# A change to a kernel

A Trainium2 kernel in raw Bass. Each change is traced through the code before it is run; then its result is given, and at the end why.

## The inputs

From the reference program:

~~~python
D_MODEL = 1024
BATCH = 1
SEQ = 256
DEPTH = 2
DEC_BATCH = 1
DEC_SEQ = 1024
PAST_LEN = 256
GRID_W = 64
HEAD_DIM = 64
A_HEADS = 8
A_KV_HEADS = 2
A_GROUP = A_HEADS // A_KV_HEADS
A_WIDTH = A_HEADS * HEAD_DIM
B_HEADS = 4
B_QK_DIM = 32
B_V_DIM = 64
B_WIDTH = B_HEADS * B_V_DIM
C_HEADS = 4
C_DK = 32
C_DV = 64
C_WIDTH = C_HEADS * C_DV
GATE_RANK = 16
GLA_TAU = 16.0
CHUNK = 64
D_MIX = A_WIDTH + B_WIDTH + C_WIDTH
Q_BLOCK = 128
ROPE_THETA = 10000.0
EPS = 1e-6
IN_SIZES = (A_WIDTH, A_KV_HEADS * HEAD_DIM, A_KV_HEADS * HEAD_DIM,
            B_HEADS * 2 * B_QK_DIM, B_HEADS * 2 * B_QK_DIM, B_WIDTH,
            C_HEADS * C_DK, C_HEADS * C_DK, C_WIDTH, 2 * GATE_RANK, D_MIX)
IN_WIDTH = sum(IN_SIZES)
kernel_name = 'hybrid_diffusion_parallel_heads_step'
~~~

The reference program's inputs, by name, type and shape:

~~~text
x_prompt: float32 [1, 256, 1024]
x_sample: float32 [1, 1024, 1024]
c: float32 [1, 1024]
cache_a_k: float32 [1, 2, 2, 256, 64]
cache_a_v: float32 [1, 2, 2, 256, 64]
cache_b_k: float32 [1, 2, 4, 256, 64]
cache_b_v: float32 [1, 2, 4, 256, 64]
state_c_fwd: float32 [1, 2, 4, 32, 64]
state_c_bwd: float32 [1, 2, 4, 32, 64]
c_ctx: float32 [1024]
w_mod: float32 [2, 1024, 3072]
b_mod: float32 [2, 3072]
g_pre: float32 [2, 1024]
g_post: float32 [2, 1024]
w_in: float32 [2, 1024, 3104]
w_out: float32 [2, 1024, 1024]
a_q_gain: float32 [2, 64]
a_k_gain: float32 [2, 64]
b_lambda_q1: float32 [2, 32]
b_lambda_k1: float32 [2, 32]
b_lambda_q2: float32 [2, 32]
b_lambda_k2: float32 [2, 32]
b_out_gain: float32 [2, 64]
c_gate_w_fwd: float32 [2, 16, 128]
c_gate_b_fwd: float32 [2, 128]
c_gate_w_bwd: float32 [2, 16, 128]
c_gate_b_bwd: float32 [2, 128]
c_out_gain: float32 [2, 64]
~~~

## The kernel

This version passes the check below. Parts that the changes do not touch are left out, as marked.

~~~python
from contextlib import ExitStack
import concourse.bass as bass
from concourse import mybir
F32 = mybir.dt.float32
F32R = mybir.dt.float32r
ACT = mybir.ActivationFunctionType
ALU = mybir.AluOpType
AX_X = mybir.AxisListType.X
P = 128
D_MODEL = 1024
DEPTH = 2
SEQ, DEC_SEQ, PAST = 256, 1024, 256
GRID_W = 64
HEAD_DIM = 64
A_HEADS, A_KV = 8, 2
B_HEADS, B_QK, B_V = 4, 32, 64
C_HEADS, C_DK, C_DV = 4, 32, 64
RANK, TAU = 16, 16.0
EPS = 1e-6
ROPE_THETA = 10000.0
KD = D_MODEL // P
TS = DEC_SEQ // P
TP = SEQ // P
T = TS + TP
TOK = T * P
NB = 512
Z_COLS = 3 * NB
# ... lines 28 to 30 left out
IN_WIDTH = U_COL0 + D_MODEL
BLOCKS = [("z", 2 * NB, NB), ("z", 0, NB), ("z", NB, NB), ("c", C_COL0, NB),
          ("u", U_COL0, NB), ("u", U_COL0 + NB, NB), ("lr", LR_COL0, P)]
Z_BLOCKS = 3
RING = 12
STAGES = 4
def tile_rows(t):
    return slice(t * P, (t + 1) * P)
class Chain:
    def __init__(self, eng, sem):
        self.eng, self.sem, self.n = eng, sem, 0
    def __call__(self, ins):
        self.n += 1
        ins.then_inc(self.sem, 1)
        self.eng.wait_ge(self.sem, self.n)
class ProjectionFront:
    def __init__(self, nc, ctx, l, io, per, s):
        self.l, self.io, self.per, self.s = l, io, per, s
        self.stage = ctx.enter_context(nc.sbuf_tensor("w_stage", [P, STAGES, NB], F32))
        self.xs = ctx.enter_context(nc.sbuf_tensor("x_tiles", [P, 2, D_MODEL], F32))
        self.xn = ctx.enter_context(nc.sbuf_tensor("x_normed", [P, D_MODEL], F32))
        self.ss = ctx.enter_context(nc.sbuf_tensor("x_stats", [P, 3, T], F32))
        self.tp = [ctx.enter_context(nc.psum_tensor(f"h_tr{i}", [P, KD, P], F32)) for i in range(2)]
    def load_x(self, sp, t):
        s, io = self.s, self.io
        if t >= 2:
            sp.wait_ge(s["p_xn"], t - 1)
        new, old, r = ((io["y_sample"], io["x_sample"], t * P) if t < TS
                       else (io["y_prompt"], io["x_prompt"], (t - TS) * P))
        with sp.If(self.l < 1):
            sp.dma_start(self.xs[:, t % 2, :], old[r:r + P, :]).then_inc(s[f"p_x{t % 2}"], 16)
        with sp.Else():
            sp.dma_start(self.xs[:, t % 2, :], new[r:r + P, :]).then_inc(s[f"p_x{t % 2}"], 16)
    def load_w(self, sp, first, end):
        s = self.s
        for n in range(first, min(end, KD * len(BLOCKS))):
            (_, c0, cols), k = BLOCKS[n // KD], n % KD
            if n >= STAGES:
                sp.wait_ge(s["p_wlo"], n - STAGES + 1)
            sp.dma_start(self.stage[:, n % STAGES, 0:cols],
                         self.io["w_in"][bass.ds(self.l, 1), k * P:(k + 1) * P, c0:c0 + cols].rearrange("a p n -> (a p) n")
                         ).then_inc(s[f"p_w{n % STAGES}"], 16)
    def square(self, act, t):
        s, ss = self.s, self.ss
        act.wait_ge(s[f"p_x{t % 2}"], 16 * (t // 2 + 1))
        if t:
            act.wait_ge(s["p_turned"], t)
        act.activation(self.xn[:, :], self.xs[:, t % 2, :], ACT.Square, accum_out=ss[:, 0, t:t + 1]).then_inc(s["p_sq"], 1)
        act.wait_ge(s["p_sq"], t + 1)
        act.activation(ss[:, 1, t:t + 1], ss[:, 0, t:t + 1], ACT.Sqrt, bias=self.per["eps"][:, :],
                       scale=1.0 / D_MODEL).then_inc(s["p_std"], 1)
    def norm_x(self, dve, t):
        s, ss = self.s, self.ss
        dve.wait_ge(s["p_std"], t + 1)
        dve.reciprocal(ss[:, 2, t:t + 1], ss[:, 1, t:t + 1]).then_inc(s["p_rstd"], 1)
        dve.wait_ge(s["p_rstd"], t + 1)
        dve.tensor_scalar(self.xn[:, :], self.xs[:, t % 2, :], ss[:, 2, t:t + 1], None, ALU.mult).then_inc(s["p_xn"], 1)
    def turn(self, pe, t):
        s = self.s
        pe.wait_ge(s["p_xn"], t + 1)
        if t >= 2:
            pe.wait_ge(s["p_h32"], t - 1)
        for k in range(KD):
            mm = pe.transpose(self.tp[t % 2][:, k, :], self.xn[:, k * P:(k + 1) * P], self.per["ident"][:, :])
        mm.then_inc(s["p_turned"], 1)
def modulation_block(nc, l, io, per, f, s):
    NT = 3 * KD
    PARTS = 3
    HEAD = 2 * D_MODEL
    with ExitStack() as ctx:
        def sb(name, shape, dt=F32):
            return ctx.enter_context(nc.sbuf_tensor(name, shape, dt))
# ... lines 103 to 112 left out
        acc = [ctx.enter_context(nc.psum_tensor(f"mod_acc{i}", [P, NB], F32)) for i in range(PARTS)]
        tr = ctx.enter_context(nc.psum_tensor("mod_tr", [P, NB], F32))
# ... lines 115 to 117 left out
        def layer(ap):
            return ap[bass.ds(l, 1)]
        @block.sync
        def _(sp):
            def load_w(k, c0, c1):
                sp.dma_start(w[:, k, c0:c1], io["w_mod"][bass.ds(l, 1), k * P:(k + 1) * P, c0:c1].rearrange("a p n -> (a p) n")
                             ).then_inc(s[f"m_w{k}" if c0 == 0 else f"m_g{k}"], 16)
            load_w(0, 0, HEAD)
            f.load_x(sp, 0)
            for k in range(1, KD):
                load_w(k, 0, HEAD)
            f.load_x(sp, 1)
            for k in range(KD):
                load_w(k, HEAD, 3 * D_MODEL)
            f.load_w(sp, 0, STAGES)
        @block.tensor
        def _(pe):
            def products(pair, first, end):
                for k in (2 * pair, 2 * pair + 1):
                    pe.wait_ge(s[f"m_w{k}" if first == 0 else f"m_g{k}"], 16)
                for a in range(first, end):
                    for c in range(2):
                        for r in range(2):
                            x = 32 * (2 * c + r)
                            n0 = (2 * a + c) * NB
                            mm = pe.matmul(acc[a][x:x + 32, :], cond[:, 2 * pair + r, :], w[:, 2 * pair + r, n0:n0 + NB],
                                           start=(pair == 0), stop=(pair == KD // 2 - 1), tile_position=(0, x))
                    if pair == KD // 2 - 1:
                        mm.then_inc(s["m_used"], 1)
            def turn(a):
                pe.wait_ge(s["m_evac"], a + 1)
                for m in range(NB // P):
                    mm = pe.matmul(cols[a][:, m, :, :].rearrange("p c g -> p (c g)"), parts[:, a, m * P:(m + 1) * P], per["sel"][:, :],
                                   start=True, stop=True)
                mm.then_inc(s["m_turned"], 1)
# ... lines 153 to 166 left out
        def _(act):
            C = C_HEADS * C_DK
# ... lines 169 to 193 left out
        def _(dve):
            do = Chain(dve, s["m_dve"])
            def both(ap, n):
                return ap.unsqueeze(1).broadcast_to([P, 2, n])
            def add_bias(out, a):
                for g in range(2):
                    do(dve.tensor_tensor(out[:, g, :].rearrange("p (c m) -> p c m", c=2), cols[a][:, :, :, g].rearrange("p m c -> p c m"),
                                         bcols[:, a * KD:(a + 1) * KD].rearrange("p (c m) -> p c m", c=2), ALU.add))
# ... lines 202 to 206 left out
            do(dve.tensor_tensor(prod[:, :, :], lams[:, 0:4:2, :], lams[:, 1:4:2, :], ALU.mult))
            dve.tensor_reduce(dots[:, :], prod[:, :, :], AX_X, ALU.add).then_inc(s["m_dot"], 2)
            dve.wait_ge(s["m_exp"], 1)
            do(dve.tensor_tensor(per["neg_lam"][:, :], dots[:, 1:2], dots[:, 0:1], ALU.subtract))
# ... lines 211 to 223 left out
def projection_block(nc, l, io, per, f, s):
    with ExitStack() as ctx:
        def sb(name, shape, dt=F32):
            return ctx.enter_context(nc.sbuf_tensor(name, shape, dt))
# ... lines 228 to 237 left out
        zp = [ctx.enter_context(nc.psum_tensor(f"z_acc{i}", [P, NB], F32)) for i in range(4)]
        block = ctx.enter_context(nc.Block())
        Zs, Us = io["Zs"], io["Us"]
        NW = KD * len(BLOCKS)
        def group(t):
            return 0 if t < TS else 1
# ... lines 244 to 255 left out
        U_BLOCK = [kind for kind, _, _ in BLOCKS].index("u")
        U_USE0 = first_use[U_BLOCK]
        def new_stores(slot, i):
            return sum(2 for j in range(slot, i, 3) if j % T >= TS and BLOCKS[j // T][1] > 0)
        def tok_block(tb):
            return slice(tb * NB, min((tb + 1) * NB, TOK))
        def free_ring(eng, n):
            b, k = divmod(n - RING, KD)
            if k < KD - 1:
                eng.wait_ge(s["p_wfree"], b * (KD - 1) + k + 1)
            else:
                eng.wait_ge(s["p_acc"], last_use[b] + 1)
# ... lines 268 to 282 left out
            def store_u(i):
                b, what, j = uses[i]
                q = Z_BLOCKS * T + i - U_USE0
                tb = tok_block(j)
                sp.wait_ge(s["p_ev"], i + 1)
                r0 = BLOCKS[b][1] - U_COL0 + int(what[1]) * P
                sp.dma_start(Us[r0:r0 + P, tb], zo[:, q % 3, 0:tb.stop - tb.start]).then_inc(s[f"p_out{q % 3}"], 16)
# ... lines 290 to 345 left out
            def hi_h(t):
                act.wait_ge(s["p_h32"], t + 1)
                act.copy(h_hi[:, :, tile_rows(t)], h32[:, :, :]).then_inc(s["p_hhi"], 1)
            def hi_w(n):
                cols = BLOCKS[n // KD][2]
                act.wait_ge(s[f"p_w{n % STAGES}"], 16 * (n // STAGES + 1))
                if n >= RING:
                    free_ring(act, n)
                act.copy(w_hi[:, n % RING, 0:cols], stage[:, n % STAGES, 0:cols]).then_inc(s["p_whi"], 1)
# ... lines 355 to 379 left out
            def head_std(i):
                if BLOCKS[i // T][1] > NB:
                    return
                heads = A_HEADS if BLOCKS[i // T][1] == 0 else A_KV
                n = i - T + 1
                act.wait_ge(s["p_hss"], n)
                act.activation(hst[:, i % 2, 1, 0:heads], hst[:, i % 2, 0, 0:heads], ACT.Sqrt, bias=per["eps"][:, :],
                               scale=1.0 / HEAD_DIM).then_inc(s["p_hstd"], 1)
# ... lines 388 to 410 left out
        def _(pool):
            for n in range(NW):
                cols = BLOCKS[n // KD][2]
                pool.wait_ge(s["p_whi"], n + 1)
                pool.tensor_tensor(w_lo[:, n % RING, 0:cols], stage[:, n % STAGES, 0:cols],
                                   w_hi[:, n % RING, 0:cols].bitcast(F32), ALU.subtract).then_inc(s["p_wlo"], 1)
        @block.vector
        def _(dve):
            do = Chain(dve, s["p_dve"])
            def affine(t):
                g = group(t)
                dve.wait_ge(s["p_turned"], t + 1)
                if t:
                    dve.wait_ge(s["p_h"], t)
                for k in range(KD):
                    ins = dve.tensor_scalar(h32[:, k, :], tp[t % 2][:, k, :], per["h_scale"][:, g, k:k + 1],
                                            per["h_shift"][:, g, k:k + 1], ALU.mult, ALU.add)
                ins.then_inc(s["p_h32"], 1)
            def lo_h(t):
                dve.wait_ge(s["p_hhi"], t + 1)
                dve.tensor_tensor(h_lo[:, :, tile_rows(t)], h32[:, :, :], h_hi[:, :, tile_rows(t)].bitcast(F32),
                                  ALU.subtract).then_inc(s["p_h"], 1)
            def heads_view(ap, heads):
                return ap.rearrange("p (h d) -> p h d", h=heads)
# ... lines 435 to 448 left out
            def head_sums(i):
                c0 = BLOCKS[i // T][1]
                if c0 > NB:
                    return
                heads = A_HEADS if c0 == 0 else A_KV
                dve.wait_ge(s["p_ev"], i + 1)
                w = heads * HEAD_DIM
                dve.tensor_reduce(hst[:, i % 2, 0, 0:heads], heads_view(tm[:, 0, 0:w], heads), AX_X,
                                  ALU.add).then_inc(s["p_hss"], 1)
            def finish_tile(i):
                b, t = divmod(i, T)
# ... lines 460 to 509 left out
CHUNK = 64
NC_S, NC_P = DEC_SEQ // CHUNK, SEQ // CHUNK
S_SLOTS = NC_S + 1 + NC_P + 1
def gla_block(nc, l, io, per, mid, att, s):
    CD, CV = C_HEADS * C_DK, C_HEADS * C_DV
    with ExitStack() as ctx:
        def sb(name, shape, dt=F32):
            return ctx.enter_context(nc.sbuf_tensor(name, shape, dt))
        def ps(name):
            return ctx.enter_context(nc.psum_tensor(name, [P, NB], F32))
# ... lines 520 to 537 left out
        oc = mid["oc"]
        def slot0(t):
            return 0 if t < TS else NC_S + 1
        def step_of(d, t, c):
            n = 2 * (t if t < TS else t - TS) + c
            chunks = NC_S if t < TS else NC_P
            return n if d == 0 else chunks - 1 - n
        backward = list(range(T - 1, TS - 1, -1)) + list(range(TS - 1, -1, -1))
        @block.sync
        def _(sp):
# ... lines 548 to 559 left out
            for d, name in enumerate(("new_state_c_fwd", "new_state_c_bwd")):
                for h in range(C_HEADS):
                    sp.dma_start(io[name][bass.ds(l, 1), h, :, :].rearrange("a x y -> (a x) y"),
                                 st[h * C_DK:(h + 1) * C_DK, d, S_SLOTS - 1, h * C_DV:(h + 1) * C_DV]).then_inc(s["g_new"], 16)
            sp.wait_ge(s["g_new"], 16 * 2 * C_HEADS)
        @block.tensor
        def _(pe):
# ... lines 567 to 575 left out
            def running_sums(t):
                if t == 2:
                    pe.wait_ge(s["g_gate"], 2)
                if t >= 2:
                    pe.wait_ge(s["g_exp"], t - 1)
                for d in range(2):
                    mm = pe.matmul(cum_ps[t % 2][:, d * P:(d + 1) * P], gate[:, t, d * CD:(d + 1) * CD], per["tri"][:, d, :],
                                   start=True, stop=True)
                mm.then_inc(s["g_cum"], 1)
# ... lines 585 to 634 left out
        def _(pool):
            def blockdiag(t):
                b = t % 2
                pool.wait_ge(s["g_qt"], t + 1)
                if t >= 2:
                    pool.wait_ge(s["g_at"], 2 * t - 2)
                for d in range(2):
                    ins = pool.tensor_tensor(qbd[:, b, d, :, :], qt[:, t, d, :].unsqueeze(1).broadcast_to([P, C_HEADS, P]),
                                             per["bdmask"][:, :].unsqueeze(2).broadcast_to([P, C_HEADS, P]), ALU.mult)
                ins.then_inc(s["g_qbd"], 1)
            pool.wait_ge(s["a_ones"], 4)
            split(pool, s, per, att, "A", 0, 0)
# ... lines 647 to 650 left out
        def _(act):
# ... lines 652 to 663 left out
            def exps(t):
# ... lines 665 to 674 left out
                for d in range(2):
                    for c in range(2):
                        cols = slice(c * CHUNK, (c + 1) * CHUNK)
                        ins = act.activation(ex[:, b, 2, d, cols], cum[:, d, cols], ACT.Exp, scale=-1.0 / TAU,
                                             bias=lc[:, b, d, c:c + 1])
                ins.then_inc(s["g_exp"], 1)
            exps(0)
            for t in range(T):
# ... lines 683 to 692 left out
        def _(dve):
# ... lines 694 to 709 left out
            def both(ap):
                return ap.unsqueeze(1).broadcast_to([P, 2, P])
            def scale_qk(t):
                b = t % 2
                dve.wait_ge(s["g_exp"], t + 1)
                if t >= 2:
                    dve.wait_ge(s["g_at"], 2 * t - 2)
                q, k = both(per["cqT"][:, tile_rows(t)]), both(per["ckT"][:, tile_rows(t)])
                dve.scalar_tensor_tensor(out=qt[:, t, :, :], in0=q, scalar=float(C_DK) ** -0.5, in1=ex[:, b, 0, :, :],
                                         op0=ALU.mult, op1=ALU.mult).then_inc(s["g_qt"], 1)
                dve.tensor_tensor(kt[:, b, 0, :, :], k, ex[:, b, 1, :, :], ALU.mult)
                dve.tensor_tensor(kt[:, b, 1, :, :], k, ex[:, b, 2, :, :], ALU.mult).then_inc(s["g_mul"], 1)
            def advance(d, t, c):
                n = slot0(t) + step_of(d, t, c)
                do(dve.scalar_tensor_tensor(out=st[:, d, n + 1, :], in0=st[:, d, n, :], scalar=el[:, t, d, c:c + 1],
                                            in1=st[:, d, n + 1, :], op0=ALU.mult, op1=ALU.add))
            scale_qk(0)
            for t in range(T):
                b = t % 2
                for d in range(2):
                    dve.wait_ge(s["g_at"], 2 * t + d + 1)
                    if t >= 2:
                        dve.wait_ge(s["g_o"], t - 1)
                    dve.tensor_tensor(am[:, b, d, :, :], at_ps[d][:, :].rearrange("p (h i) -> p h i", h=C_HEADS),
                                      per["tri"][:, d, :].unsqueeze(1).broadcast_to([P, C_HEADS, P]),
                                      ALU.mult).then_inc(s["g_am"], 1)
                if t + 1 < T:
                    scale_qk(t + 1)
                dve.wait_ge(s["g_ds"], t + 1)
                for c in range(2):
                    for d in range(2):
                        dst = st[:, d, slot0(t) + step_of(d, t, c) + 1, :].rearrange("p (h e) -> p h e", h=C_HEADS)
                        ins = dve.tensor_tensor(dst, ds_ps[c][:, d * CV:(d + 1) * CV].rearrange("p (h e) -> p h e", h=C_HEADS),
                                                per["bdmask"][:, :].unsqueeze(2).broadcast_to([P, C_HEADS, C_DV]), ALU.mult)
                ins.then_inc(s["g_dsm"], 1)
                dve.wait_ge(s["g_dsm"], t + 1)
                if t == 0:
                    dve.wait_ge(s["g_st0"], 16 * 2 * C_HEADS)
                for c in range(2):
                    advance(0, t, c)
            def join(n):
                t = backward[n]
                dve.wait_ge(s["g_inter"], n + 1)
                dve.tensor_tensor(oc[:, t, :], cum_ps[n % 2][:, 0:CV], oi[:, t, :], ALU.add).then_inc(s["g_oc"], 1)
            dve.wait_ge(s["g_oi"], T)
            for n, t in enumerate(backward):
                advance(1, t, 1)
                advance(1, t, 0)
                dve.sem_inc(s["g_bwd"], 1)
                if n == TP - 1:
                    dve.sem_inc(s["g_chain"], 1)
                if n >= 2:
                    join(n - 2)
            join(T - 2)
            join(T - 1)
KT = (PAST + DEC_SEQ + SEQ) // P
KT_S = (PAST + DEC_SEQ) // P
KEYS = KT * P
STEPS = KT_S + 1
PROMPT_AT = 5
TILE_AT = (0, 1, 2, 3, 4, None, 5, 6, 7, 8, 9)
GROUPS = ((0, 1), (2, 3), (4, 5), (6, 7), (8, 9))
LAST = 10
UNITS = 2 * A_HEADS
PREP = 30
PREP_Q, PREP_MAX, PREP_LAST = 3, 6, 27
NPB = 6
DIRECT = 1
SCORE_BANKS, WORK_BANKS = 3, 4
CHUNKS = 2 * KT_S + 1
PROMPT_USE = 20
SLOTS = (((0, 2), (2, 2), (4, 2)), ((6, 2), (8, 3), (11, 2)), ((13, 2), (15, 3), (18, 2)), ((20, 2), (22, 3), (25, 2)))
QK_W = {"A": HEAD_DIM, "B": B_QK}
SPLIT_CHAIN = {"A": 4, "B": 5}
def attention_front(nc, ctx):
    def sb(name, shape, dt=F32):
        return ctx.enter_context(nc.sbuf_tensor(name, shape, dt))
    return {
        "kraw": {u: sb(f"k_raw{u}", [P, KT, QK_W[u]]) for u in "AB"},
        "qraw": {u: sb(f"q_raw{u}", [P, T, QK_W[u]]) for u in "AB"},
        "v": {u: sb(f"v{u}", [P, KT, HEAD_DIM]) for u in "AB"},
        "kst": {u: sb(f"k_stack{u}", [P, KT, P], F32R) for u in "AB"},
        "qst": {u: sb(f"q_stack{u}", [P, T, P], F32R) for u in "AB"},
        "qst2": sb("q_stackA2", [P, T, P], F32R)}
def fresh(u, h):
    return u == "B" or h % (A_HEADS // A_KV) == 0
def raw_loads(u, h):
    return sum(48 if fresh(u, x) else 16 for x in range(h + 1))
def v_loads(u, h):
    return sum(32 for x in range(h + 1) if fresh(u, x))
def load_part(sp, s, l, io, u, dst, h, what, sem):
    w = HEAD_DIM if what == "v" else QK_W[u]
    if u == "A":
        kv = h // (A_HEADS // A_KV)
        c = {"q": h * HEAD_DIM, "k": A_HEADS * HEAD_DIM + kv * HEAD_DIM,
             "v": (A_HEADS + A_KV) * HEAD_DIM + kv * HEAD_DIM}[what]
# ... lines 806 to 811 left out
    if what != "q":
        cache = io[f"cache_{u.lower()}_{what}"]
        head = h // (A_HEADS // A_KV) if u == "A" else h // 2
        c0 = (h % 2) * B_QK if (u == "B" and what == "k") else 0
        src = cache[bass.ds(l, 1), bass.ds(head, 1), :, bass.ds(c0, w)].rearrange("a b (t p) d -> p (a b t) d", p=P)
        sp.dma_start(dst[:, 0:first, 0:w], src).then_inc(s[sem], 16)
def load_qk(sp, s, l, io, att, u, h):
    if fresh(u, h):
        load_part(sp, s, l, io, u, att["kraw"][u], h, "k", f"a_raw{u}")
    load_part(sp, s, l, io, u, att["qraw"][u], h, "q", f"a_raw{u}")
def load_v(sp, s, l, io, att, u, h):
    if fresh(u, h):
        load_part(sp, s, l, io, u, att["v"][u], h, "v", f"a_v{u}")
def split(pool, s, per, att, u, h, chain0):
    n = [0]
    def do(ins):
        n[0] += 1
        ins.then_inc(s["a_pool"], 1)
        pool.wait_ge(s["a_pool"], chain0 + n[0])
    def copy(dst, src):
        one = per["one"][:, :].unsqueeze(2).broadcast_to(list(src.shape))
        return pool.tensor_tensor(dst, src, one, ALU.mult)
# ... lines 834 to 838 left out
    if u == "A":
        do(pool.tensor_tensor(ks[:, :, w:2 * w], k, ks[:, :, 0:w].bitcast(F32), ALU.subtract))
        do(copy(qs[:, :, w:2 * w], qs[:, :, 0:w].bitcast(F32)))
        ins = pool.tensor_tensor(att["qst2"][:, :, 0:w], q, qs[:, :, 0:w].bitcast(F32), ALU.subtract)
    else:
        do(pool.tensor_tensor(ks[:, :, 2 * w:3 * w], k, ks[:, :, 0:w].bitcast(F32), ALU.subtract))
        do(copy(ks[:, :, w:2 * w], ks[:, :, 0:w].bitcast(F32)))
        do(copy(qs[:, :, 2 * w:3 * w], qs[:, :, 0:w].bitcast(F32)))
        ins = pool.tensor_tensor(qs[:, :, w:2 * w], q, qs[:, :, 0:w].bitcast(F32), ALU.subtract)
    ins.then_inc(s[f"a_split{u}"], 1)
def split_lo(pool, s, att, u, h):
    w = QK_W[u]
    k, q, ks, qs = att["kraw"][u][:, :, :], att["qraw"][u][:, :, :], att["kst"][u], att["qst"][u]
    pool.wait_ge(s[f"a_hi{u}"], h)
    k_lo = ks[:, :, w:2 * w] if u == "A" else ks[:, :, 2 * w:3 * w]
    q_lo = att["qst2"][:, :, 0:w] if u == "A" else qs[:, :, w:2 * w]
    if fresh(u, h):
        pool.tensor_tensor(k_lo, k, ks[:, :, 0:w].bitcast(F32), ALU.subtract)
    pool.tensor_tensor(q_lo, q, qs[:, :, 0:w].bitcast(F32), ALU.subtract).then_inc(s[f"a_split{u}"], 1)
def attention_block(nc, l, io, per, mid, att, s):
    A, B = "A", "B"
    SCALE = {A: float(HEAD_DIM) ** -0.5, B: float(B_QK) ** -0.5}
    with ExitStack() as ctx:
        def sb(name, shape, dt=F32):
            return ctx.enter_context(nc.sbuf_tensor(name, shape, dt))
        v, kst, qst, qst2 = att["v"], att["kst"], att["qst"], att["qst2"]
        kT = {u: sb(f"kT{u}", [P, KEYS], F32R) for u in (A, B)}
        kT2 = sb("kTA2", [P, KEYS], F32R)
        qT = {u: sb(f"qT{u}", [P, TOK], F32R) for u in (A, B)}
        qT2 = {u: sb(f"qT2{u}", [P, TOK], F32R) for u in (A, B)}
        pr = sb("probs", [P, NPB, DEC_SEQ])
        acc = sb("prob_sums", [P, 2, DEC_SEQ])
        nmx = sb("neg_max_parts", [P, T, 3])
        rs = sb("recip_sums", [P, NB])
        rsp = sb("recip_prompt", [P, P])
        csq = sb("c_squares", [P, 2, C_HEADS * C_DV])
        stats = sb("c_stats", [P, 3, T, C_HEADS])
        sc = [ctx.enter_context(nc.psum_tensor(f"scores{i}", [P, NB], F32)) for i in range(SCORE_BANKS)]
        ob = ctx.enter_context(nc.psum_tensor("att_out", [P, NB], F32))
        wk = [ctx.enter_context(nc.psum_tensor(f"work{i}", [P, NB], F32)) for i in range(WORK_BANKS)]
        block = ctx.enter_context(nc.Block())
        m_cols = {A: qst2[:, :, HEAD_DIM], B: qst[B][:, :, 3 * B_QK]}
        def of_unit(p):
            return "AB"[p % 2], p // 2
        def summed(p):
            return KT_S - DIRECT
        def adds(p, i):
            before = sum(summed(x) - 1 for x in range(p))
            j = len([t for t in TILE_AT[:i + 1] if t is not None and t < summed(p)])
            return before + max(j - 1, 1)
        def chunk(p, i, c=0):
            return p * CHUNKS + 2 * i + c - (1 if i > PROMPT_AT else 0)
        def exps_done(p, i):
            return chunk(p, i, 0 if i == PROMPT_AT else 1) + 1
        def wanted(p, i):
            u, h = of_unit(p)
            return i >= PREP_Q or fresh(u, h)
        uses = [("prep", 0, i) for i in range(PREP) if wanted(0, i)]
        for p in range(UNITS):
            nxt = [("prep", p + 1, i) for i in range(PREP) if wanted(p + 1, i)] if p + 1 < UNITS else []
            at = len([x for x in nxt if x[2] < PROMPT_USE])
            uses += nxt[:at] + [("prompt", p, 0)] + nxt[at:] + [("sums", p, 0)]
        place = {x: n for n, x in enumerate(uses)}
        by_act = {n for n, (kind, p, i) in enumerate(uses) if kind == "prep" and (i < PREP_Q or i >= PREP_LAST)}
        act_count, work_count = [0], [0]
        for n, x in enumerate(uses):
            act_count.append(act_count[-1] + (n in by_act))
            work_count.append(work_count[-1] + (x[0] == "prep"))
        def prep_use(p, i):
            return place["prep", p, i]
        def prompt_use(p):
            return place["prompt", p, 0]
        def sums_use(p):
            return place["sums", p, 0]
        def worked(p, i):
            return work_count[prep_use(p, i) + 1]
        def wait_read(eng, x):
            if x in by_act:
                eng.wait_ge(s["a_wkact"], act_count[x + 1])
            else:
                eng.wait_ge(s["a_wkdve"], x + 1 - act_count[x + 1])
        def work_bank(eng, x):
            if x >= WORK_BANKS:
                wait_read(eng, x - WORK_BANKS)
            return wk[x % WORK_BANKS]
        def halves(t):
            return [(slice(c * HEAD_DIM, (c + 1) * HEAD_DIM), slice(c * t, (c + 1) * t)) for c in range(2)]
        @block.sync
        def _(sp):
            su, wst = output_front(per)
            for t in range(2):
                load_su(sp, s, io, su, t)
            for k in range(2):
                load_wo(sp, s, l, io, wst, k)
            for p in range(UNITS - 2):
                u, h = of_unit(p)
                sp.wait_ge(s[f"a_split{u}"], h + 1)
                load_qk(sp, s, l, io, att, u, h + 1)
                sp.wait_ge(s["a_pv"], (p + 1) * STEPS)
                load_v(sp, s, l, io, att, u, h + 1)
        @block.gpsimd
        def _(pool):
            for p in range(UNITS):
                u, h = of_unit(p)
                for j in range(1, summed(p)):
# ... lines 944 to 947 left out
                    if j == 1:
                        if p >= 2:
                            pool.wait_ge(s["a_sum"], p - 1)
                        ins = pool.tensor_tensor(a, pr[:, (n - 1) % NPB, :], pr[:, n % NPB, :], ALU.add)
                    else:
                        pool.wait_ge(s["a_add"], adds(p, i) - 1)
                        ins = pool.tensor_tensor(a, a, pr[:, n % NPB, :], ALU.add)
                    ins.then_inc(s["a_add"], 1)
                    if j == 6 and p + 2 < UNITS:
                        split_lo(pool, s, att, u, h + 1)
        @block.tensor
        def _(pe):
            def prep(p, i):
# ... lines 961 to 974 left out
                elif i < PREP_MAX or i >= PREP_LAST:
                    g = i - (PREP_Q if i < PREP_MAX else PREP_LAST)
                    src = qst2 if u == A and i >= PREP_LAST else qst[u]
                    for t in range(4 * g, min(4 * g + 4, T)):
                        mm = pe.matmul(bank[:, (t - 4 * g) * P:(t - 4 * g + 1) * P], src[:, t, :], per["ident_r"][:, :],
# ... lines 980 to 1012 left out
            def weigh(p, i):
# ... lines 1014 to 1017 left out
                if i == 0:
                    pe.wait_ge(s[f"a_v{u}"], v_loads(u, h))
                    pe.wait_ge(s["a_out"], p + 1)
                j = TILE_AT[i]
                if j is not None:
# ... lines 1023 to 1034 left out
            def sums(p):
                bank = work_bank(pe, sums_use(p))
                for j in range(summed(p), KT_S):
                    last = pr[:, (p * STEPS + TILE_AT.index(j)) % NPB, :]
                    for rows, q in halves(NB):
                        pe.matmul(bank[rows, :], per["ones"][:, :], last[:, q], start=(j == summed(p)), stop=False)
                pe.wait_ge(s["a_add"], adds(p, LAST))
                for rows, q in halves(NB):
                    mm = pe.matmul(bank[rows, :], per["ones"][:, :], acc[:, p % 2, q], start=False, stop=True)
                mm.then_inc(s["a_sum"], 1)
            def pieces(p, first, n):
                if p < UNITS:
                    for i in range(first, first + n):
                        if wanted(p, i):
                            prep(p, i)
            def ahead(p, i):
                for c in range(1 if i == PROMPT_AT else 2):
                    scores(p, i, c)
            def run_unit(p):
                nxt = p + 1
                for g in range(len(GROUPS) - 1):
                    for piece, step in zip(SLOTS[g], GROUPS[g + 1]):
                        pieces(nxt, *piece)
                        ahead(p, step)
                    pieces(nxt, *SLOTS[g][-1])
                    for i in GROUPS[g]:
                        weigh(p, i)
                ahead(p, LAST)
                for i in GROUPS[-1]:
                    weigh(p, i)
                pieces(nxt, PREP_LAST, PREP - PREP_LAST)
                weigh(p, LAST)
                sums(p)
                if nxt < UNITS:
                    for i in GROUPS[0]:
                        ahead(nxt, i)
            for i in range(PREP):
                prep(0, i)
            for i in GROUPS[0]:
                ahead(0, i)
            for p in range(UNITS):
                run_unit(p)
        @block.scalar
        def _(act):
            def stand(p, i):
# ... lines 1080 to 1082 left out
                if i < PREP_Q:
                    cols = slice(i * NB, (i + 1) * NB)
                    ins = act.copy(kT[u][:, cols], bank[:, :])
                    if u == A:
                        ins = act.copy(kT2[0:HEAD_DIM, cols], bank[0:HEAD_DIM, :])
                else:
                    g = i - PREP_LAST
                    cols = slice(g * NB, min((g + 1) * NB, TOK))
                    ins = act.copy(qT2[u][:, cols], bank[:, 0:cols.stop - cols.start])
                ins.then_inc(s["a_wkact"], 1)
            def exps(p, i):
                u, h = of_unit(p)
                n = p * STEPS + i
                if n >= NPB:
                    po, before = divmod(n - NPB, STEPS)
                    act.wait_ge(s["a_pv"], n - NPB + 1)
                    act.wait_ge(s["a_add"], adds(po, before))
                    j = TILE_AT[before]
                    if j is not None and j >= summed(po):
                        act.wait_ge(s["a_sum"], po + 1)
                for c in range(1 if i == PROMPT_AT else 2):
                    m = chunk(p, i, c)
                    act.wait_ge(s["a_scores"], m + 1)
                    act.activation(pr[:, n % NPB, c * NB:(c + 1) * NB], sc[m % SCORE_BANKS][:, :], ACT.Exp,
                                   scale=SCALE[u]).then_inc(s["a_exp"], 1)
            def split_hi(u, h):
# ... lines 1109 to 1120 left out
            def run_unit(p):
                u, h = of_unit(p)
                nxt = p + 1 if p + 1 < UNITS else None
                for i in range(STEPS):
                    exps(p, i)
# ... lines 1126 to 1130 left out
                        if i == LAST:
                            for x in range(PREP_LAST, PREP):
                                stand(nxt, x)
                    elif i == PROMPT_AT:
                        act.wait_ge(s["g_css"], 1)
                        act.activation(stats[:, 1, :, :], stats[:, 0, :, :], ACT.Sqrt, bias=per["eps"][:, :],
                                       scale=1.0 / C_DV).then_inc(s["g_cstd"], 1)
                    if i == PROMPT_AT and p + 2 < UNITS:
                        split_hi(u, h + 1)
            for i in range(PREP):
                if i < PREP_Q or i >= PREP_LAST:
                    stand(0, i)
            for p in range(UNITS):
                run_unit(p)
        @block.vector
        def _(dve):
            def maxima(p):
                u, h = of_unit(p)
                for i in range(PREP_Q, PREP_MAX):
                    cols = slice((i - PREP_Q) * NB, min((i - PREP_Q + 1) * NB, TOK))
                    dve.wait_ge(s["a_work"], worked(p, i))
                    dve.tensor_copy(qT[u][:, cols], wk[prep_use(p, i) % WORK_BANKS][:, 0:cols.stop - cols.start]
                                    ).then_inc(s["a_wkdve"], 1)
                for i in range(PREP_MAX, PREP_LAST):
                    if p and i == PROMPT_USE:
                        prompt_output(p - 1)
                    m = i - PREP_MAX
                    bank = wk[prep_use(p, i) % WORK_BANKS]
                    dve.wait_ge(s["a_work"], worked(p, i))
                    if m < 2 * TS:
                        dst, src = nmx[:, m // 2, m % 2:m % 2 + 1], bank[:, :]
                    else:
                        q0 = 2 * (m - 2 * TS)
                        dst = nmx[:, q0:q0 + 2, 2] if q0 < TS else m_cols[u][:, TS:T]
                        src = bank[:, :].rearrange("p (t n) -> p t n", t=2)
                    dve.tensor_reduce(dst, src, AX_X, ALU.max, negate=True).then_inc(s["a_wkdve"], 1)
                wait_read(dve, prep_use(p, PREP_LAST - 1))
                dve.tensor_reduce(m_cols[u][:, 0:TS], nmx[:, 0:TS, :], AX_X, ALU.min).then_inc(s["a_nm"], 1)
            def weighted(p, o, r, first, n):
                u, h = of_unit(p)
                for c, (rows, _) in enumerate(halves(n)):
                    cols = slice(first + c * n, first + (c + 1) * n)
                    if u == A:
                        d0 = (h % 2) * HEAD_DIM
                        ins = dve.tensor_tensor(mid["oa"][d0:d0 + HEAD_DIM, h // 2, cols], o[rows, 0:n], r[rows, 0:n], ALU.mult)
                    else:
                        bh, half = divmod(h, 2)
                        d0 = (bh % 2) * HEAD_DIM
                        dst = mid["ob"][d0:d0 + HEAD_DIM, half, bh // 2, cols]
                        if half:
                            ins = dve.scalar_tensor_tensor(out=dst, in0=o[rows, 0:n], scalar=per["neg_lam"][rows, 0:1],
                                                           in1=r[rows, 0:n], op0=ALU.mult, op1=ALU.mult)
                        else:
                            ins = dve.tensor_tensor(dst, o[rows, 0:n], r[rows, 0:n], ALU.mult)
                return ins
            def prompt_output(p):
                bank = wk[prompt_use(p) % WORK_BANKS]
                dve.wait_ge(s["a_pv"], p * STEPS + PROMPT_AT + 1)
                dve.reciprocal(rsp[:, :], bank[:, P:2 * P]).then_inc(s["a_rs"], 1)
                dve.wait_ge(s["a_rs"], p + 1)
                weighted(p, bank, rsp, DEC_SEQ, P).then_inc(s["a_wkdve"], 1)
            def output(p):
                dve.wait_ge(s["a_sum"], p + 1)
                dve.reciprocal(rs[:, :], wk[sums_use(p) % WORK_BANKS][:, :]).then_inc(s["a_wkdve"], 1)
                wait_read(dve, sums_use(p))
                weighted(p, ob, rs, 0, NB).then_inc(s["a_out"], 1)
            def gla_norm():
                do = Chain(dve, s["g_norm"])
                oc = mid["oc"]
                for t in range(0, T, 2):
                    do(dve.tensor_tensor(csq[:, :, :], oc[:, t:t + 2, :], oc[:, t:t + 2, :], ALU.mult))
                    ins = dve.tensor_reduce(stats[:, 0, t:t + 2, :], csq[:, :, :].rearrange("p t (h e) -> p t h e", h=C_HEADS), AX_X,
                                            ALU.add)
                    if t + 2 < T:
                        do(ins)
                ins.then_inc(s["g_css"], 1)
                dve.wait_ge(s["g_cstd"], 1)
                do(dve.reciprocal(stats[:, 2, :, :], stats[:, 1, :, :]))
                o4 = oc[:, :, :].rearrange("p t (h e) -> p (t h) e", h=C_HEADS)
                r3 = stats[:, 2, :, :].rearrange("p t h -> p (t h)").unsqueeze(2).broadcast_to([P, T * C_HEADS, C_DV])
                do(dve.tensor_tensor(o4, o4, r3, ALU.mult))
                do(dve.tensor_tensor(o4, o4, per["gains"][:, 3, :].unsqueeze(1).broadcast_to([P, T * C_HEADS, C_DV]), ALU.mult))
            dve.memset(kT2[HEAD_DIM:, :].bitcast(F32), 0.0).then_inc(s["a_out"], 1)
            dve.wait_ge(s["a_out"], 1)
            dve.memset(kT2[HEAD_DIM:HEAD_DIM + 2, :].bitcast(F32), 1.0)
            maxima(0)
            for p in range(UNITS - 1):
                maxima(p + 1)
                output(p)
            gla_norm()
            prompt_output(UNITS - 1)
            output(UNITS - 1)
def output_front(per):
    su = per["cv"][:, :, :].rearrange("p t c -> p (t c)")[:, 0:2 * D_MODEL].rearrange("p (b k t) -> p b k t", b=2, k=KD)
    return su, [per["cqT"], per["ckT"]]
def load_su(sp, s, io, su, t):
    sp.dma_start(su[:, t % 2, :, :], io["Us"][:, tile_rows(t)].rearrange("(k p) t -> p k t", p=P)).then_inc(s[f"o_su{t % 2}"], 16)
def load_wo(sp, s, l, io, wst, k):
    sp.dma_start(wst[k % 4][:, 0:D_MODEL], io["w_out"][bass.ds(l, 1), k * P:(k + 1) * P, :].rearrange("a p n -> (a p) n")
                 ).then_inc(s[f"o_w{k % 4}"], 16)
def output_block(nc, l, io, per, mid, s):
    KA, KB, KC = 4, 2, 2
    with ExitStack() as ctx:
        def sb(name, shape, dt=F32):
            return ctx.enter_context(nc.sbuf_tensor(name, shape, dt))
# ... lines 1236 to 1249 left out
        tp = [ctx.enter_context(nc.psum_tensor(f"c_tr{i}", [P, KC, P], F32)) for i in range(2)]
        bs = [ctx.enter_context(nc.psum_tensor(f"b_sums{i}", [P, KB, P], F32)) for i in range(2)]
        yp = [ctx.enter_context(nc.psum_tensor(f"y_acc{i}", [P, D_MODEL], F32)) for i in range(2)]
        block = ctx.enter_context(nc.Block())
        def group(t):
            return 0 if t < TS else 1
        BY_VECTOR = (2, 5)
        def wait_lo(eng, k):
            if k in BY_VECTOR:
                eng.wait_ge(s["o_wlo_dve"], BY_VECTOR.index(k) + 1)
            else:
                eng.wait_ge(s["o_wlo"], len([j for j in range(k + 1) if j not in BY_VECTOR]))
        def lo_part(eng, k):
            eng.wait_ge(s["o_whi"], k + 1)
            eng.tensor_tensor(w_lo[:, k, :], wst[k % 4][:, 0:D_MODEL], w_hi[:, k, :].bitcast(F32),
                              ALU.subtract).then_inc(s["o_wlo_dve" if k in BY_VECTOR else "o_wlo"], 1)
        @block.sync
        def _(sp):
            def next_su(t):
                sp.wait_ge(s["o_mix"], t - 1)
                load_su(sp, s, io, su, t)
            def load_x(t):
                if t >= 2:
                    sp.wait_ge(s["o_y"], t - 1)
                new, old, r = ((io["y_sample"], io["x_sample"], t * P) if t < TS
                               else (io["y_prompt"], io["x_prompt"], (t - TS) * P))
                with sp.If(l < 1):
                    sp.dma_start(xt[:, t % 2, :], old[r:r + P, :]).then_inc(s[f"o_x{t % 2}"], 16)
                with sp.Else():
                    sp.dma_start(xt[:, t % 2, :], new[r:r + P, :]).then_inc(s[f"o_x{t % 2}"], 16)
            def store(t):
                dst, r = (io["y_sample"], t * P) if t < TS else (io["y_prompt"], (t - TS) * P)
                sp.wait_ge(s["o_y"], t + 1)
                sp.dma_start(dst[r:r + P, :], yt[:, t % 2, :]).then_inc(s[f"o_st{t % 2}"], 16)
# ... lines 1284 to 1303 left out
        def _(pe):
            def turn(t):
                if t >= 2:
                    pe.wait_ge(s["o_mix"], t - 1)
                for k in range(KC):
                    mm = pe.transpose(tp[t % 2][:, k, :], mid["oc"][:, t, k * P:(k + 1) * P], per["ident"][:, :])
                mm.then_inc(s["o_turned"], 1)
                pe.wait_ge(s["o_bsq"], t + 1)
                if t >= 2:
                    pe.wait_ge(s["o_bstd"], t - 1)
                pe.matmul(bs[t % 2][:, :, :].rearrange("p k t -> p (k t)"), per["pair_ones"][:, :],
                          bsq[:, :, :].rearrange("p k t -> p (k t)"), start=True, stop=True).then_inc(s["o_bss"], 1)
# ... lines 1316 to 1335 left out
            def b_std(t):
                act.wait_ge(s["o_bss"], t + 1)
                if t >= 2:
                    act.wait_ge(s["o_bn"], t - 1)
                act.activation(bst[:, t % 2, :, :], bs[t % 2][:, :, :], ACT.Sqrt, bias=per["eps"][:, :],
                               scale=1.0 / B_V).then_inc(s["o_bstd"], 1)
            def hi(t):
                act.wait_ge(s["o_mix"], t + 1)
                if t >= 2:
                    act.wait_ge(s["o_acc"], t - 1)
                act.copy(m_hi[:, t % 2, :, :], mx[:, :, :]).then_inc(s["o_mhi"], 1)
            def w_split(k):
                act.wait_ge(s[f"o_w{k % 4}"], 16 * (k // 4 + 1))
                act.copy(w_hi[:, k, :], wst[k % 4][:, 0:D_MODEL]).then_inc(s["o_whi"], 1)
# ... lines 1350 to 1374 left out
        def _(pool):
            for k in range(KD):
                if k not in BY_VECTOR:
                    lo_part(pool, k)
        @block.vector
        def _(dve):
            do = Chain(dve, s["o_dve"])
            def b_diff(t):
                o = mid["ob"]
                if t:
                    dve.wait_ge(s["o_bss"], t)
                do(dve.tensor_tensor(bd[:, t % 2, :, :], o[:, 0, :, tile_rows(t)], o[:, 1, :, tile_rows(t)], ALU.add))
                dve.tensor_tensor(bsq[:, :, :], bd[:, t % 2, :, :], bd[:, t % 2, :, :], ALU.mult).then_inc(s["o_bsq"], 1)
# ... lines 1388 to 1401 left out
            def lo(t):
                dve.wait_ge(s["o_mhi"], t + 1)
                dve.tensor_tensor(m_lo[:, t % 2, :, :], mx[:, :, :], m_hi[:, t % 2, :, :].bitcast(F32),
                                  ALU.subtract).then_inc(s["o_mlo"], 1)
            def finish(t):
                b, g = t % 2, group(t)
                dve.wait_ge(s["o_std"], t + 1)
                do(dve.reciprocal(yst[:, 2, t:t + 1], yst[:, 1, t:t + 1]))
                dve.wait_ge(s["o_gp"], 16 * 2)
                dve.scalar_tensor_tensor(out=yt[:, b, :], in0=yp[b][:, :], scalar=yst[:, 2, t:t + 1], in1=gp[:, g, :],
                                         op0=ALU.mult, op1=ALU.mult).then_inc(s["o_y1"], 1)
                dve.wait_ge(s["o_y1"], t + 1)
                dve.wait_ge(s[f"o_x{b}"], 16 * (t // 2 + 1))
                dve.tensor_tensor(yt[:, b, :], yt[:, b, :], xt[:, b, :], ALU.add).then_inc(s["o_y"], 1)
            b_diff(0)
            b_diff(1)
# ... lines 1418 to 1431 left out
def prologue_block(nc, io, per, s):
    with ExitStack() as ctx:
        crow = ctx.enter_context(nc.sbuf_tensor("cond_rows", [2 * KD, P], F32))
        tr = ctx.enter_context(nc.psum_tensor("cond_tr", [P, NB], F32))
# ... lines 1436 to 1444 left out
        def _(sp):
            for dst, src in loads:
                sp.dma_start(dst, src).then_inc(s["c_load"], 16)
        @block.vector
        def _(dve):
# ... lines 1450 to 1458 left out
            dve.tensor_tensor(per["sel"][:, :].rearrange("p (c g) -> p c g", c=2), eye[:, :, 0, 0:2], eye[:, :, 1, 0:2],
                              ALU.add).then_inc(s["c_set"], 1)
            dve.wait_ge(s["c_set"], 8)
            for r in range(2):
# ... lines 1463 to 1465 left out
        def _(pe):
            pe.wait_ge(s["c_load"], 16 * len(loads))
            pe.transpose(tr[:, 0:2 * KD], crow[:, :], per["ident"][0:2 * KD, 0:2 * KD]).then_inc(s["c_tr"], 1)
        @block.scalar
        def _(act):
            act.wait_ge(s["c_tr"], 1)
            act.activation(per["cond"][:, :, :].rearrange("p k g -> p g k"), tr[:, 0:2 * KD].rearrange("p (g k) -> p g k", g=2),
                           ACT.Silu).then_inc(s["c_silu"], 1)
            act.wait_ge(s["c_silu"], 1)
SEMS = (["c_load", "c_set", "c_tr", "c_silu"]
# ... lines 1476 to 1485 left out
def program(nc, io):
    with ExitStack() as ctx:
        def sb(name, shape, dt=F32):
            return ctx.enter_context(nc.sbuf_tensor(name, shape, dt))
        s = {n: ctx.enter_context(nc.semaphore(n)) for n in SEMS}
# ... lines 1491 to 1501 left out
        io["Zs"] = nc.dram_tensor("z_scratch", [TOK, Z_COLS], F32).ap()
        io["Us"] = nc.dram_tensor("u_scratch", [D_MODEL, TOK], F32).ap()
        io["Gs"] = nc.dram_tensor("post_scratch", [2, D_MODEL], F32).ap()
        prologue_block(nc, io, per, s)
        with nc.Fori(0, DEPTH) as l:
# ... lines 1507 to 1510 left out
            with ExitStack() as branch:
                mid = {n: branch.enter_context(nc.sbuf_tensor(n, shape, F32)) for n, shape in (
# ... lines 1513 to 1519 left out
_OUTS = {"y_prompt": (1, SEQ, D_MODEL), "y_sample": (1, DEC_SEQ, D_MODEL),
# ... lines 1521 to 1531 left out
    def rope(d):
        half = d // 4
        freq = (f(ROPE_THETA) ** (-np.arange(half, dtype=f) / f(half))).astype(f)
        cos, sin = [], []
        for pos in (t // GRID_W, t % GRID_W):
            ang = pos.astype(f)[:, None] * freq[None, :]
            cos += [np.cos(ang), np.cos(ang)]
            sin += [-np.sin(ang), np.sin(ang)]
        return np.stack([np.concatenate(cos, 1), np.concatenate(sin, 1)]).astype(f)
# ... lines 1541 to 1543 left out
def kernel(**inputs):
# ... lines 1545 to 1549 left out
    for name, a in {**inputs, **shape_constants()}.items():
        a = np.ascontiguousarray(a)
        arrays[f"in_{name}"] = a
        io[name] = nc.dram_tensor(f"in_{name}", a.shape, mybir.dt.from_np(a.dtype), kind="ExternalInput").ap()
    for name, shape in _OUTS.items():
        io[name] = nc.dram_tensor(f"out_{name}", shape, F32, kind="ExternalOutput").ap()
# ... lines 1556 to 1564 left out
~~~

## The check

Each version is built for the chip and then run in the instruction-level simulator with its race detector on. The run must end, and the outputs must be finite and agree with the reference within bounds. A version can fail by a data race, a semaphore race, a deadlock, NaN or inf, wrong values, a read of memory that it has not written, or a refusal by the build. The simulator fills memory that was never written with NaN and refuses most reads of bytes that still belong to an earlier tile.

## Change 1, to the kernel above

~~~diff
--- before.py
+++ after.py
@@ -768,17 +768,17 @@
 STEPS = KT_S + 1
 PROMPT_AT = 5
 TILE_AT = (0, 1, 2, 3, 4, None, 5, 6, 7, 8, 9)
-GROUPS = ((0, 1), (2, 3), (4, 5), (6, 7), (8, 9))
+GROUPS = ((0, 1), (2, 3, 4), (5, 6, 7), (8, 9))
 LAST = 10
 UNITS = 2 * A_HEADS
 PREP = 30
 PREP_Q, PREP_MAX, PREP_LAST = 3, 6, 27
-NPB = 6
+NPB = 8
 DIRECT = 1
 SCORE_BANKS, WORK_BANKS = 3, 4
 CHUNKS = 2 * KT_S + 1
-PROMPT_USE = 20
-SLOTS = (((0, 2), (2, 2), (4, 2)), ((6, 2), (8, 3), (11, 2)), ((13, 2), (15, 3), (18, 2)), ((20, 2), (22, 3), (25, 2)))
+PROMPT_USE = 27
+SLOTS = (((0, 2), (2, 2), (4, 2), (6, 2)), ((8, 2), (10, 2), (12, 2), (14, 3)), ((17, 3), (20, 3), (23, 4)))
 QK_W = {"A": HEAD_DIM, "B": B_QK}
 SPLIT_CHAIN = {"A": 4, "B": 5}
 def attention_front(nc, ctx):
@@ -870,9 +870,8 @@
         acc = sb("prob_sums", [P, 2, DEC_SEQ])
         nmx = sb("neg_max_parts", [P, T, 3])
         rs = sb("recip_sums", [P, NB])
-        rsp = sb("recip_prompt", [P, P])
-        csq = sb("c_squares", [P, 2, C_HEADS * C_DV])
-        stats = sb("c_stats", [P, 3, T, C_HEADS])
+        rsp, csq = rs[:, 0:P], rs[:, 0:C_HEADS * C_DV]
+        stats = rs[:, 3 * P:3 * P + 3 * T * C_HEADS].rearrange("p (a t h) -> p a t h", a=3, t=T)
         sc = [ctx.enter_context(nc.psum_tensor(f"scores{i}", [P, NB], F32)) for i in range(SCORE_BANKS)]
         ob = ctx.enter_context(nc.psum_tensor("att_out", [P, NB], F32))
         wk = [ctx.enter_context(nc.psum_tensor(f"work{i}", [P, NB], F32)) for i in range(WORK_BANKS)]
@@ -1152,8 +1151,6 @@
                     dve.tensor_copy(qT[u][:, cols], wk[prep_use(p, i) % WORK_BANKS][:, 0:cols.stop - cols.start]
                                     ).then_inc(s["a_wkdve"], 1)
                 for i in range(PREP_MAX, PREP_LAST):
-                    if p and i == PROMPT_USE:
-                        prompt_output(p - 1)
                     m = i - PREP_MAX
                     bank = wk[prep_use(p, i) % WORK_BANKS]
                     dve.wait_ge(s["a_work"], worked(p, i))
@@ -1166,6 +1163,8 @@
                     dve.tensor_reduce(dst, src, AX_X, ALU.max, negate=True).then_inc(s["a_wkdve"], 1)
                 wait_read(dve, prep_use(p, PREP_LAST - 1))
                 dve.tensor_reduce(m_cols[u][:, 0:TS], nmx[:, 0:TS, :], AX_X, ALU.min).then_inc(s["a_nm"], 1)
+                if p:
+                    prompt_output(p - 1)
             def weighted(p, o, r, first, n):
                 u, h = of_unit(p)
                 for c, (rows, _) in enumerate(halves(n)):
@@ -1186,6 +1185,7 @@
             def prompt_output(p):
                 bank = wk[prompt_use(p) % WORK_BANKS]
                 dve.wait_ge(s["a_pv"], p * STEPS + PROMPT_AT + 1)
+                dve.wait_ge(s["a_out"], p + 1)
                 dve.reciprocal(rsp[:, :], bank[:, P:2 * P]).then_inc(s["a_rs"], 1)
                 dve.wait_ge(s["a_rs"], p + 1)
                 weighted(p, bank, rsp, DEC_SEQ, P).then_inc(s["a_wkdve"], 1)
@@ -1196,12 +1196,12 @@
                 weighted(p, ob, rs, 0, NB).then_inc(s["a_out"], 1)
             def gla_norm():
                 do = Chain(dve, s["g_norm"])
+                dve.wait_ge(s["a_out"], UNITS)
                 oc = mid["oc"]
-                for t in range(0, T, 2):
-                    do(dve.tensor_tensor(csq[:, :, :], oc[:, t:t + 2, :], oc[:, t:t + 2, :], ALU.mult))
-                    ins = dve.tensor_reduce(stats[:, 0, t:t + 2, :], csq[:, :, :].rearrange("p t (h e) -> p t h e", h=C_HEADS), AX_X,
-                                            ALU.add)
-                    if t + 2 < T:
+                for t in range(T):
+                    do(dve.tensor_tensor(csq, oc[:, t, :], oc[:, t, :], ALU.mult))
+                    ins = dve.tensor_reduce(stats[:, 0, t, :], csq.rearrange("p (h e) -> p h e", h=C_HEADS), AX_X, ALU.add)
+                    if t + 1 < T:
                         do(ins)
                 ins.then_inc(s["g_css"], 1)
                 dve.wait_ge(s["g_cstd"], 1)
~~~

### Trace

1. The diff, hunk by hunk.
 - Constants: `GROUPS` goes from five pairs to four groups (2, 3, 3, 2 steps), `NPB` from 6 to 8, `PROMPT_USE` from 20 to 27, and `SLOTS` from four tuples to three. They drive PE issue order, slots of `pr`, and the use numbering of the four `wk` banks.
 - Buffers: `rsp`, `csq` and `stats` stop being tensors and become views of `rs` [P, 512]. `csq` shrinks to one tile of 256 columns.
 - `maxima`: `prompt_output(p - 1)` moves from i == 20 to after the `m_cols` reduce.
 - `prompt_output`: adds a wait `a_out >= p + 1`.
 - `gla_norm`: adds a wait `a_out >= UNITS` and loops over single tiles.

2. Do the new slots cover every piece once? `SLOTS[0]` gives 0-7, `SLOTS[1]` gives 8, 9, 10, 11, 12, 13, 14-16, and `SLOTS[2]` gives 17-19, 20-22, 23-26. `zip` pairs the first 3, 3 and 2 entries with `GROUPS[1]`, `[2]`, `[3]`, and `SLOTS[g][-1]` takes the remaining one. `pieces(nxt, PREP_LAST, ...)` adds 27-29. All 30 pieces are issued, in order. Steps 2-4, 5-7, 8-9 and `LAST` also appear once.

3. Does `PROMPT_USE` match PE order? Step 5 is in `GROUPS[2]`, weighed at g == 2 after piece 26 and before 27. `uses` puts the prompt after pieces below 27. PE order and numbering agree. On DVE the prompt increments `a_wkdve` after piece 26's read, again matching. `wait_read(dve, prep_use(p, PREP_LAST - 1))` precedes it and counts only up to piece 26, which is already issued.

4. Can the moved prompt deadlock? For p < 15 the uses run prompt x, preps 27, 28, 29 at x+1..x+3, and sums at x+4. `work_bank` for sums waits for the prompt's read. DVE reaches that after reading piece 26 and after `a_pv >= p * STEPS + 6`, both produced by PE before `sums(p)`. The new wait for p = 0 needs 1, given by the memset. For p = 7 it needs 8: memset plus outputs 0-6. For p = 15 it needs 16: memset plus outputs 0-14. All come from earlier DVE instructions, whose own `a_sum` waits concern earlier units. No cycle.

5. `pr` with eight slots: `exps(p, 7)` has n - 8 = step 10 of unit p-1 and waits for its `a_pv`, its adds and `a_sum >= p`. PE finished unit p-1, sums included, before step 7 of unit p. Step 6 recycles step 9 of p-1, also weighed. Step 8 recycles step 0 of the same unit, weighed at g == 0, before `ahead(p, 8)`. Step 10 recycles step 2, weighed at g == 1, before `ahead(p, LAST)`. Score banks are taken in the unchanged chunk order. The largest unweighed run is steps 2-7, six slots. No cycle from the printed lines. The stand calls inside ACT's `run_unit` are partly left out, and so are the bodies of `prep`, `scores` and `weigh` in part. Pieces 4 and 5 still follow `ahead(p, 3)`, and pieces 6 and 7 now come after `ahead(p, 4)` instead of before it.

6. Space: `pr` grows by 2 * 1024 * 4 = 8192 bytes per partition. Removed are 512 (`rsp`), 2048 (`csq`) and 480 (`stats`). Net growth is 5152 bytes. The total cannot be formed, since allocations in `program` are left out.

7. Views: `stats` covers columns 384 to 384 + 3*10*4 = 504, inside 512. `csq` covers 0-255 and `rsp` 0-127. `stats` and `csq` are disjoint. The partition dimension is untouched, and slicing and splitting a contiguous free dimension is ordinary. ACT writes `stats[:, 1]` in SBUF, which is legal. Every column read is first written under its view: `csq` by the multiply, `stats[0]` by ten reduces, `stats[1]` by ACT after `g_css`, `stats[2]` and `rsp` by reciprocals.

8. `gla_norm` against `output(14)`: the last `weighted` reads `rs` and increments `a_out` to 16, and the new wait asks for 16 before `csq` is written. Within the loop the multiply is chained by `do`, and the reduce by `do(ins)` for t < 9, so `csq` at t+1 is written only after its reader is complete. The last reduce goes through `g_css`, ACT and `g_cstd`. The final use of `stats[2]` is chained by `do`. Later writes of `rs` are ordered after all of this.

9. `output(p-1)` against `prompt_output(p)`: the reader of `rs` is covered by `a_out >= p + 1`. Closed for all p.

10. `prompt_output(p)` against `output(p)` is a new pair, because `rsp` and `rs` were different tensors. `weighted(p, bank, rsp, DEC_SEQ, P)` reads `rs[:, 0:128]` and increments `a_wkdve`. `output(p)` then does `dve.wait_ge(s["a_sum"], p + 1)` and `dve.reciprocal(rs[:, :], ...)`, overwriting the same columns. For p <= 14, step 4 showed PE's sums waiting for the prompt's `a_wkdve`, so `a_sum` carries the completion back. Closed there.

11. The last unit, p = 15, has no next preps. The tail of `uses` is prep(15,27), prep(15,28), prep(15,29), sums 14, prompt 15, sums 15. If sums 15 is x, then x - 4 is prep(15,28), whose reader is ACT. So `sums(15)` does not wait for the prompt's read, and `a_sum` can reach 16 before DVE begins `prompt_output(15)`.

12. Does another wait close it? After the two `weighted` instructions of `prompt_output(15)`, the next DVE instruction is the wait on `a_sum`, then the reciprocal. `wait_read(dve, sums_use(p))` comes after the reciprocal. `a_rs` is waited for before the weighted reads and says nothing of their end. The read of `rs[:, 0:128]` and its overwrite therefore have only DVE queue order.

13. Is queue order enough? The Trainium skill's VectorE page describes a drain after each op but says it is not a data-visibility fence, and that an instruction that is not held can start before earlier ones have finished. It measures stale reads after writes; for a write after a read the Trainium skill does not say. The printed code pays for this very case elsewhere: `affine` waits for its own engine's `p_h` before rewriting `h32`, although `lo_h` had already waited for ACT's copy. `do(ins)` guards `csq`, and `gla_norm` gained `a_out >= UNITS` for the same kind of pair. Later increments do stand for earlier instructions, as in `split_lo`, but here no wait follows any such increment.

14. Values: in-order streaming would likely give correct numbers even so, and the remaining arithmetic is unchanged.

15. Weighing: no deadlock was found, numbering agrees, and views are disjoint where live together. The one open pair is the last unit's `weighted` read of `rsp` against `reciprocal(rs)`, fixed by program structure on every schedule. The forecast is a race reported there, with real doubt whether same-engine queue order satisfies the detector for a write after a read. Space is the smaller risk.

Verdict before the run: it fails with a data race (chance of passing: 45 in 100).

### Result

The version failed with a data race.

~~~text
RaceCondition: Single-core race (core 0)
WRITE(recip_sums) without proper synchronization with prior op READ(recip_sums) which is DVE instruction #1038, but this WRITE is only synchronized with DVE instructions through #1037.
Prior Instruction I-11064 : DVE TensorScalarPtr wait:S[a_rs]>=16 out=[dt.float32@ob_set+332544:[[5120, 64], [1, 128]]] in=[dt.float32@work0_set:[[512, 64], [1, 128]], dt.float32@neg_lam_set:[[1, 64], [1, 1]], dt.float32@recip_sums_set:[[512, 64], [1, 128]]] op0=AluOpType.mult reverse0=False op1=AluOpType.mult reverse1=False apply_transpose=False is_tensor_scalar_addr=False is_scalar_tensor_tensor=True is_tensor_tensor_scan=False negate_second_output=False 
Current Instruction I-11067 : DVE Reciprocal wait:S[a_sum]>=16 out=[dt.float32@recip_sums_set:[[512, 128], [1, 512]]] in=[dt.float32@work1_set:[[512, 128], [1, 512]]]  update:S[a_wkdve]++1
~~~

## Trying a fix

Steps 11 and 12 found this fault: DVE #1038, I-11064, is a `weighted` read in `prompt_output(15)`. I-11067, the reciprocal of `output(15)`, overwrites `recip_sums` knowing DVE only through #1037. The repair tried here supplies a wait for the prompt's `a_wkdve` increment before that reciprocal.

~~~diff
--- before.py
+++ after.py
@@ -1192,4 +1192,5 @@
             def output(p):
                 dve.wait_ge(s["a_sum"], p + 1)
+                wait_read(dve, prompt_use(p))
                 dve.reciprocal(rs[:, :], wk[sums_use(p) % WORK_BANKS][:, :]).then_inc(s["a_wkdve"], 1)
                 wait_read(dve, sums_use(p))
~~~

The last of the two `weighted` instructions increments `a_wkdve`, and `wait_read` asks for the count through `prompt_use(p)`, so both reads are covered before `rs` is rewritten. For every unit that increment comes earlier on DVE, so no cycle arises, and no buffer grows. The other reuses of `rs` have the waits of steps 8 and 9. The remaining risk is a fault later than the reported one, such as in the next layer or `output_block`. Chance of passing: 91 in 100.

The patched version passed the check.

The pass confirms that the added wait closes the reported pair and that no later fault shows, though the patched version was not run on a chip. It cures the fault and keeps the whole change. For units 0 to 14 the wait asks only for what `a_sum` already carries; in unit 15 it gives up any overlap of the prompt's last reads with the reciprocal.

## Why change 1 failed

The deciding rule comes from the message: DVE queue order alone does not order a write after an earlier read of the same bytes. Before the change the separate tensor `recip_prompt` kept this pair from arising. The Trainium skill's VectorE page measures same-engine reads after writes going stale; whether this write after a read does harm on a chip is unclear (not run).

The trace in hindsight. The forecast was right. Steps 10 to 12 decided it, and they hold: the bank-reuse wait that orders units 0 to 14 falls on another use in unit 15.

The result settles the doubt in steps 13 and 15: the detector does not accept queue order for this write after a read. The pass of the patched version settles, for the build and simulator, the space doubt of step 6 and the deadlock doubt of step 5, which rested partly on left-out lines. Step 14's guess about the values of the failing version stays untested.

To carry over. When separate scratch tensors are folded into views of one buffer, list each new reader and overwriter pair, those on one engine included, and find what orders it, directly or through other engines, beyond queue order. Check the last unit by itself, since a bank-reuse wait that orders the earlier units may land on another use there.
